# A change to a kernel

A Trainium2 kernel in Tile. Each change is traced through the code before it is run; then its result is given, and at the end why.

## The inputs

From the reference program:

~~~python
D_MODEL = 1024
BATCH = 1
SEQ = 2048
DEPTH = 1
HEAD_DIM = 64
RWKV_HEADS = 8
RWKV_WIDTH = RWKV_HEADS * HEAD_DIM
DECAY_LORA = 32
AAA_LORA = 32
ATTN_HEADS = 8
ATTN_WIDTH = ATTN_HEADS * HEAD_DIM
MIX_WIDTH = RWKV_WIDTH + ATTN_WIDTH
Q_RANK = 256
KV_RANK = 128
IDX_HEADS = 4
IDX_DIM = 64
TOPK_MAX = 256
Q_BLOCK = 128
NORM_EPS = 1e-6
LN_EPS = 1e-5
GN_EPS = 64e-5
SHIFT_SIZES = [RWKV_WIDTH, RWKV_WIDTH, RWKV_WIDTH, DECAY_LORA, AAA_LORA]
SHIFT_COLS = sum(SHIFT_SIZES)
IN_SIZES = [SHIFT_COLS, RWKV_WIDTH, Q_RANK, KV_RANK, IDX_DIM, IDX_HEADS, ATTN_WIDTH]
IN_COLS = sum(IN_SIZES)
SHIFT_SPLITS = np.cumsum(SHIFT_SIZES)[:-1].tolist()
IN_SPLITS = np.cumsum(IN_SIZES)[:-1].tolist()
kernel_name = "hymba_rwkv7_dsa_hybrid"
_drawn_inputs = setup_inputs
def setup_inputs(seed: int = 0) -> dict:
    key = jax.random.key(seed)
    ks = jax.random.split(key, 24)
    L = DEPTH
    f32 = jnp.float32
    nrm = lambda k, shape, scale: scale * jax.random.normal(k, shape, f32)
    gain = lambda k, shape: 1.0 + 0.05 * jax.random.normal(k, shape, f32)
    hd = (L, RWKV_HEADS, HEAD_DIM)
    return {
        "x": nrm(ks[0], (BATCH, SEQ, D_MODEL), 1.0),
        "norm_g": gain(ks[1], (L, D_MODEL)),
        "w_in": nrm(ks[2], (L, D_MODEL, IN_COLS), D_MODEL ** -0.5),
        "mu_shift": jax.random.uniform(ks[3], (L, SHIFT_COLS), f32),
        "w0": jax.random.uniform(ks[4], (L, RWKV_WIDTH), f32, -2.0, 2.0),
        "w_up": nrm(ks[5], (L, DECAY_LORA, RWKV_WIDTH), 0.5 * DECAY_LORA ** -0.5),
        "a0": nrm(ks[6], (L, RWKV_WIDTH), 0.5),
        "a_up": nrm(ks[7], (L, AAA_LORA, RWKV_WIDTH), 0.5 * AAA_LORA ** -0.5),
        "k_k": 0.85 + 0.05 * jax.random.normal(ks[8], hd, f32),
        "k_a": gain(ks[9], hd),
        "r_k": nrm(ks[10], hd, 0.1),
        "gn_g": gain(ks[11], hd),
        "gn_b": nrm(ks[12], hd, 0.02),
        "q_norm_g": gain(ks[13], (L, Q_RANK)),
        "kv_norm_g": gain(ks[14], (L, KV_RANK)),
        "w_uq": nrm(ks[15], (L, Q_RANK, ATTN_WIDTH), Q_RANK ** -0.5),
        "w_uk": nrm(ks[16], (L, ATTN_HEADS, KV_RANK, HEAD_DIM), KV_RANK ** -0.5),
        "w_uv": nrm(ks[17], (L, ATTN_HEADS, KV_RANK, HEAD_DIM), KV_RANK ** -0.5),
        "w_qidx": nrm(ks[18], (L, Q_RANK, IDX_HEADS * IDX_DIM), Q_RANK ** -0.5),
        "kidx_g": gain(ks[19], (L, IDX_DIM)),
        "kidx_b": nrm(ks[20], (L, IDX_DIM), 0.02),
        "w_out": nrm(ks[21], (L, MIX_WIDTH, D_MODEL), MIX_WIDTH ** -0.5),
        "final_g": gain(ks[22], (D_MODEL,)),
    }
def setup_inputs(seed=0):
    import zlib
    import numpy as np
    out = dict(_drawn_inputs(seed))
    spreads = {}
    factors = {'k_k': 200.0,
     'gn_g': 9.408,
     'gn_b': 24.479,
     'q_norm_g': 6.994,
     'kv_norm_g': 8.0,
     'kidx_g': 7.665,
     'kidx_b': 8.0,
     'w_up': 2.828,
     'k_a': 2.845,
     'r_k': 2.78}
    for name, (base, spread) in spreads.items():
        noise = np.random.default_rng([zlib.crc32(name.encode()), seed]).standard_normal(out[name].shape)
        drawn = base * np.exp(spread * noise) if base else spread * noise
        out[name] = __import__('jax').numpy.asarray(drawn.astype(out[name].dtype))
    for name, factor in factors.items():
        out[name] = (out[name] * factor).astype(out[name].dtype)
    return out
~~~

## The kernel

This version passes the check below. Parts that the changes do not touch are left out, as marked.

~~~python
from contextlib import ExitStack, contextmanager
import concourse.bass as bass
import concourse.tile as tile
from concourse import mybir
from concourse._compat import with_exitstack
F32 = mybir.dt.float32
F32R = mybir.dt.float32r
BF16 = mybir.dt.bfloat16
I32 = mybir.dt.int32
U16 = mybir.dt.uint16
F16 = mybir.dt.float16
AF = mybir.ActivationFunctionType
OP = mybir.AluOpType
AX = mybir.AxisListType
PSUM = bass.MemoryType.PSUM
T = 2048
D = 1024
NB = 16
NG = 4
KD = 8
HD = 64
NP = 4
TOPK = 256.0
BIG = 2.0 ** 100
STEPS = 12
LOW = -3.0e38
DEC = 0.6065306597126334
C_R, C_K, C_V, C_WD, C_GR, C_QD, C_KV, C_KI, C_WI, C_GA = (
    0, 512, 1024, 1536, 1600, 2112, 2368, 2496, 2560, 2564)
@with_exitstack
def kernel_body(ctx: ExitStack, tc: tile.TileContext, x, norm_g, w_in, mu_shift, w0, w_up, a0, a_up,
# ... lines 32 to 34 left out
    V, S, G, PE = nc.vector, nc.scalar, nc.gpsimd, nc.tensor
    dma = nc.sync.dma_start
    uid = [0]
    def nm(s):
        uid[0] += 1
        return f"{s}_{uid[0]}"
    consts = ctx.enter_context(tc.tile_pool(name="consts", bufs=1))
    def const(shape, dt, name):
        return consts.tile(shape, dt, name=name, tag=name)
    def dram(shape, dt, name):
        return tc.dram_tile(shape, dt, name=name)
# ... lines 46 to 56 left out
    def on_act(b):
        return b % 2 == 0
    ident = const([128, 128], F32, "ident")
    V.memset(ident, 1.0)
    G.affine_select(ident, ident, pattern=[[1, 128]], base=0, channel_multiplier=-1,
                    compare_op=OP.is_equal, fill=0.0)
# ... lines 63 to 72 left out
    def colvec(ap, n, name):
        t = const([128, n], F32, name)
        dma(t, ap.rearrange("(n p) -> p n", p=128))
        return t
# ... lines 77 to 102 left out
    def rpow(out_ap, in_ap):
        G.tensor_tensor(out_ap, in_ap, mhalf[:in_ap.shape[0], :in_ap.shape[-1]], op=OP.pow)
    def f32(ap):
        return ap.bitcast(F32)
    @contextmanager
    def later():
        old = tc.cur_priority
        tc.cur_priority = old + 1000000
        yield
        tc.cur_priority = old
    def pools(stack, name, side):
        return (stack.enter_context(tc.tile_pool(name=name, bufs=1, side=side, reuse_waits="tile")),
                stack.enter_context(tc.tile_pool(name=name + "p", bufs=1, side=side, space=PSUM, reuse_waits="tile")))
# ... lines 116 to 133 left out
    with tc.tile_pool(name="pB", bufs=1) as pb, tc.tile_pool(name="pBp", bufs=1, space=PSUM) as pbp:
        any_bad = pb.tile([128, 1], F32, name="any_bad", tag="any_bad")
        V.tensor_reduce(any_bad, bad, axis=AX.X, op=OP.max)
        rows = pbp.tile([1, 1], F32, name="rows", tag="rows")
        PE.matmul(rows, any_bad, ones1, start=True, stop=True)
        flag = pb.tile([1, 1], I32, name="flag", tag="flag")
        V.tensor_scalar(flag, rows, 0.5, None, op0=OP.is_gt)
# ... lines 141 to 143 left out
    if dbg:
        for n in dbg:
            v = locals().get(n)
            for i, t in enumerate(v if isinstance(v, list) else [v]):
# ... lines 148 to 151 left out
                o = nc.dram_tensor(f"dbg_{n}_{i}", list(t.shape), t.dtype, kind="ExternalOutput").ap()
                dma(o, t)
class NS:
    def __init__(self, d):
        self.__dict__.update(d)
def picker(e, tls, KI, wi_a, wi_s, fast):
    tc, dma, V, S, G, PE, f32, nm = e.tc, e.dma, e.V, e.S, e.G, e.PE, e.f32, e.nm
# ... lines 159 to 170 left out
        G.affine_select(cmask, cmask, pattern=[[-1, 128]], base=0, channel_multiplier=1,
                        compare_op=OP.is_ge, fill=LOW)
# ... lines 173 to 178 left out
    def queries(j):
# ... lines 180 to 186 left out
        for hp in range(2):
            pq = e.pss.tile([128, 2, 256], F32, name=nm("lg"), tag="lg", bufs=2)
# ... lines 189 to 199 left out
    def scores(b, qh, ql):
# ... lines 201 to 203 left out
        for c0 in range(0, n, 512):
            w = min(512, n - c0)
            wp = max(w, 256)
            for h in range(4):
                lg = e.pss.tile([128, 512], F32, name=nm("lg"), tag="lg", bufs=2)
# ... lines 209 to 223 left out
    def setup_fast():
        for i in range(STEPS + 1):
            V.memset(halves[:, i:i + 1], 0.5 ** (i + 1))
        V.memset(powers[:, 0:1], -1.0)
        V.memset(powers[:, 1:3], -2.0 / 3.0)
        for i in range(8):
            V.memset(iota8[:, i:i + 1], i + 1.0)
    def quick(b, xs, on_act):
        n = (b + 1) * 128
        TE = G if on_act else V
# ... lines 234 to 238 left out
        def col(i, w=1):
            return st[:, i:i + w]
# ... lines 241 to 245 left out
        V.tensor_reduce(col(0), vm, axis=AX.X, op=OP.min)
        V.tensor_reduce(col(1), vm, axis=AX.X, op=OP.max)
# ... lines 248 to 257 left out
        G.tensor_scalar(col(4, 2), col(2, 2) if on_act else col(0, 2), col(9), None, op0=OP.mult)
        G.tensor_tensor(col(4, 2), col(4, 2), col(6, 2), op=OP.mult)
# ... lines 260 to 279 left out
        V.max(out=col(32, 8), in_=xm[:, :n])
        G.tensor_scalar(col(28), col(27), -1.0, TOPK, op0=OP.mult, op1=OP.add)
        G.tensor_scalar(col(29), col(28), 8.0, None, op0=OP.min)
        V.scalar_tensor_tensor(col(40, 8), iota8, col(29), col(32, 8), op0=OP.is_equal, op1=OP.mult)
        V.tensor_reduce(col(30), col(40, 8), axis=AX.X, op=OP.add)
        th = col(30)
        V.tensor_scalar(col(40, 8), col(32, 8), th, 0.0, op0=OP.is_gt, op1=OP.add, accum_out=col(31))
        G.tensor_tensor(col(48), col(28), col(31), op=OP.subtract)
        G.tensor_scalar(col(49), col(48), -BIG, None, op0=OP.mult)
        G.tensor_scalar(col(50), col(48), 0.5, None, op0=OP.is_lt)
# ... lines 290 to 311 left out
        def col(i):
            return st[:, i:i + 1]
# ... lines 314 to 330 left out
        def rejected(cnt0, thr, res):
            c = st[:, cnt0:cnt0 + 16]
            if on_act:
                V.tensor_scalar(c, c, float(n), 0.5, op0=OP.add, op1=OP.mult)
            V.scalar_tensor_tensor(c, c, thr, c, op0=OP.is_lt, op1=OP.mult)
            V.tensor_reduce(col(res), c, axis=AX.X, op=OP.max)
# ... lines 337 to 344 left out
        V.tensor_tensor(col(40), col(39), col(37), op=OP.subtract)
        V.tensor_scalar(col(41), col(40), BIG, None, op0=OP.mult)
# ... lines 347 to 369 left out
    def choose(js):
        for j in js:
            qh, ql = queries(j)
            for b in (2 * j, 2 * j + 1):
                xs = scores(b, qh, ql)
                with e.later():
                    (quick if fast else exact)(b, xs, e.on_act(b))
                yield
    def setup():
        setup_s()
        if fast:
            setup_fast()
    return setup, choose
def again(env):
    e = NS(env)
    with ExitStack() as st:
        e.ps_, e.pss = e.pools(st, "pS", "left")
        def tls(shape, dt, tag, bufs=1):
            return e.ps_.tile(shape, dt, name=e.nm(tag), tag=tag, bufs=bufs)
        KI = tls([128, T], F32R, "KI")
# ... lines 390 to 402 left out
def phase_as(env):
    e = NS(env)
    nc, tc, pa, ps, dma, V, S, G, PE, f32, rpow, nm = (
        e.nc, e.tc, e.pa, e.ps, e.dma, e.V, e.S, e.G, e.PE, e.f32, e.rpow, e.nm)
    ident = e.ident
    def tl(shape, dt, tag, bufs=1):
        return pa.tile(shape, dt, name=nm(tag), tag=tag, bufs=bufs)
    def pst(shape, tag, bufs=1):
        return ps.tile(shape, F32, name=nm(tag), tag=tag, bufs=bufs)
    def t2(dt=F32):
        return tl([128, 512], dt, "t2", 6)
    def tls(shape, dt, tag, bufs=1):
        return e.ps_.tile(shape, dt, name=nm(tag), tag=tag, bufs=bufs)
    gb = tl([128, D], F32, "gb")
    dma(gb, bass.AP(tensor=e.norm_g.tensor, offset=e.norm_g.offset, ap=[[0, 128], [1, D]]))
    KI = tls([128, T], F32R, "KI")
# ... lines 419 to 424 left out
    def lora_weights():
        raw = tl([128, KD, 128], F32, "wraw", 1).rearrange("p a b -> p (a b)").rearrange("p (a b) -> p a b", a=2)
        V.memset(raw, 0.0)
        for s in (0, 64):
            dma(raw[s:s + 32, 0, :], e.w_up[0])
            dma(raw[s + 32:s + 64, 1, :], e.a_up[0])
        S.activation(w2s, raw, AF.Copy)
        V.tensor_tensor(w2s[64:128], raw[64:128], f32(w2s)[64:128], op=OP.subtract)
    def load_w(cols, pad=False):
        raw = tl([128, KD, 128], F32, "wraw", 1)
        src = e.w_in[0].rearrange("(k p) c -> p k c", p=128)
        if pad:
            G.memset(raw, 0.0)
        for t0, s0, w in cols:
            dma(raw[:, :, t0:t0 + w], src[:, :, s0:s0 + w])
        wh = tl([128, KD, 128], F32R, "wh", 3)
        wl = tl([128, KD, 128], F32R, "wl", 3)
        S.activation(wh, raw, AF.Copy)
        V.tensor_tensor(wl, raw, f32(wh), op=OP.subtract)
        return wh, wl
    XH, XL = {}, {}
    def x_group(g):
# ... lines 447 to 449 left out
        for tb in range(4 * g, 4 * g + 4):
# ... lines 451 to 458 left out
            for hf in range(2):
                pt = pst([128, 4, 128], "tr", 2)
                for k in range(4):
                    kk = hf * 4 + k
                    PE.transpose(pt[:, k], xt[:, kk * 128:(kk + 1) * 128], ident)
                sl = (slice(None), slice(hf * 4, hf * 4 + 4), slice((tb % 4) * 128, (tb % 4) * 128 + 128))
                S.activation(xh[sl], pt, AF.Copy)
                V.tensor_tensor(xl[sl], pt, f32(xh)[sl], op=OP.subtract)
# ... lines 467 to 469 left out
    def x_again(g):
        XH[g] = tl([128, KD, 512], F32R, "xh", 2)
        XL[g] = tl([128, KD, 512], F32R, "xl", 2)
        G.dma_start(XH[g], e.d_x[g - 2][0])
        G.dma_start(XL[g], e.d_x[g - 2][1])
    def proj(w, g):
        wh, wl = w
        pm = pst([128, 512], "pm", 3)
        for k in range(KD):
            PE.matmul(pm, wh[:, k], XH[g][:, k], start=k == 0, stop=False)
            PE.matmul(pm, wh[:, k], XL[g][:, k], start=False, stop=False)
            PE.matmul(pm, wl[:, k], XH[g][:, k], start=False, stop=k == KD - 1)
        return pm
    def shift(pm, blk, mu, om):
        m1 = tl([128, 513], F32, "m1", 1)
        G.tensor_copy(m1[:, 0:1], carry[:, blk:blk + 1])
        S.activation(m1[:, 1:513], pm, AF.Copy, scale=mu)
        xs = t2()
        V.scalar_tensor_tensor(xs, pm, om, m1[:, 0:512], op0=OP.mult, op1=OP.add)
        G.tensor_copy(carry[:, blk:blk + 1], m1[:, 512:513])
        return xs
    def row_rsqrt(sqs, ncol, scale, eps, floor=None):
        sm = pst([128, 512], "sm", 1)
        rhs = e.ones1 if ncol == 1 else e.ones2
        for tb in range(4):
            for i, sq in enumerate(sqs):
                PE.matmul(sm[:, tb * ncol:(tb + 1) * ncol], sq[:, tb * 128:(tb + 1) * 128], rhs,
                          start=i == 0, stop=i == len(sqs) - 1)
        ss = tl([128, 16], F32, "ss", 2)
        n = 4 * ncol
        if floor is None:
            V.tensor_scalar(ss[:, :n], sm[:, :n], scale, eps, op0=OP.mult, op1=OP.add)
        else:
            V.tensor_scalar(ss[:, :n], sm[:, :n], floor, None, op0=OP.max)
        rs = tl([128, 16], F32, "rs", 2)
        rpow(rs[:, :n], ss[:, :n])
        return rs
    def row_spread(rs, ncol):
        pb = pst([128, 512], "tr", 2)
        w = 128 // ncol
        if ncol == 2:
            rx = t2()
            V.tensor_copy(rx.rearrange("p (a b) -> p a b", b=w), rs[:, :8, None].to_broadcast([128, 8, w]))
        for tb in range(4):
            src = rs[:, tb:tb + 1].to_broadcast([128, 128]) if ncol == 1 else rx[:, tb * 128:tb * 128 + 128]
            PE.transpose(pb[:, tb * 128:(tb + 1) * 128], src, ident)
        return pb
    def split_store(t, dst, sl):
        h = t2(F32R)
        l = t2(F32R)
        S.activation(h, t, AF.Copy)
        V.tensor_tensor(l, t, f32(h), op=OP.subtract)
        dma(dst[0][sl], f32(h))
        dma(dst[1][sl], f32(l))
    def index_proj(g, ws):
        t = t2()
        S.activation(t[0:68], proj(ws[0], g)[0:68], AF.Copy)
        qr, sqs = [], []
        for j in range(2):
            pm = proj(ws[1 + j], g)
            qr.append(t2())
            S.activation(qr[j], pm, AF.Copy)
        return t, qr
    def index_group(g, t, qr):
        sqs = []
        for j in range(2):
            sqs.append(t2())
            S.activation(sqs[j], qr[j], AF.Square)
        rsq = row_rsqrt(sqs, 1, 1.0 / 256, 1e-6)
# ... lines 539 to 548 left out
        ve = tl([128, 4], F32, "bve", 2)
        V.tensor_scalar(ve, mv[:, :, 1], 1e-5, None, op0=OP.add)
        rpow(rs, ve)
        for k in range(4):
            V.tensor_scalar(kn[:, k], pt[:, k][:, None, :].to_broadcast([128, 2, 64]),
                            mv[:, k, 0:1], rs[:, k:k + 1], op0=OP.subtract, op1=OP.mult)
        pk = pst([128, 512], "tr", 2)
# ... lines 556 to 558 left out
        V.tensor_scalar(kf, pk, e.kig, e.kib, op0=OP.mult, op1=OP.add)
# ... lines 560 to 563 left out
        for k in range(4):
            PE.transpose(pt[:, k], t[64:68, k * 128:(k + 1) * 128], ident[64:68, 64:68])
        S.activation(wi_a[:, 4 * g:4 * g + 4], pt, AF.Abs, scale=0.5)
        S.activation(wi_s[:, 4 * g:4 * g + 4], pt, AF.Sign)
        pb = row_spread(rsq, 1)
        for j in range(2):
            V.scalar_tensor_tensor(qr[j], qr[j], e.qgc[:, j:j + 1], pb, op0=OP.mult, op1=OP.mult)
            split_store(qr[j], e.d_cq, (slice(None), j, slice(g * 512, g * 512 + 512)))
    def lora(pm, g):
        xs = shift(pm, 12, e.mu_w, e.om_w)
# ... lines 574 to 578 left out
        V.tensor_tensor(wl, xs, f32(wh), op=OP.subtract)
        def part(p, which, bias, dst):
            def finish():
                pl = pst([128, 512], "tr", 2)
                sl = slice(p * 128, p * 128 + 128)
                PE.matmul(pl, w2s[:, which, sl], wh, start=True, stop=False)
                PE.matmul(pl, w2s[:, which, sl], wl, start=False, stop=True)
                at = t2()
                S.activation(at, pl, AF.Sigmoid, bias=bias[:, p:p + 1])
                dma(dst[p][:, g * 512:g * 512 + 512], at)
            return finish
        return [part(p, *x) for p in range(NP) for x in ((1, e.a0c, e.d_a), (0, e.w0c, e.d_sw))]
    def latent(pm, g):
        t = t2()
# ... lines 593 to 596 left out
        def finish():
            pb = row_spread(rs, 1)
            V.scalar_tensor_tensor(t, t, e.kvgc, pb, op0=OP.mult, op1=OP.mult)
            split_store(t, e.d_ckT, (slice(None), slice(g * 512, g * 512 + 512)))
            pt = pst([128, 4, 128], "tr", 2)
            for k in range(4):
                PE.transpose(pt[:, k], t[:, k * 128:(k + 1) * 128], ident)
            h = t2(F32R)
            l = t2(F32R)
            pf = pt.rearrange("p a b -> p (a b)")
            S.activation(h, pf, AF.Copy)
            V.tensor_tensor(l, pf, f32(h), op=OP.subtract)
            dma(e.d_ck[0][:, 4 * g:4 * g + 4, :], f32(h).rearrange("p (a b) -> p a b", a=4))
            dma(e.d_ck[1][:, 4 * g:4 * g + 4, :], f32(l).rearrange("p (a b) -> p a b", a=4))
        return finish
    def keys(p):
        def job(pm, g):
# ... lines 614 to 616 left out
            sq = t2()
            S.activation(sq, ks, AF.Square, scale=e.kkc[:, p:p + 1])
            rs = row_rsqrt([sq], 2, None, None, floor=1e-24)
            def finish():
                pb = row_spread(rs, 2)
                kk = t2()
                V.scalar_tensor_tensor(kk, ks, e.kkc[:, p:p + 1], pb, op0=OP.mult, op1=OP.mult)
                dma(e.d_kk[p][:, gsl], kk)
            return finish
        return job
    def shifted(p, blk, dst):
        def job(pm, g):
            xs = shift(pm, blk + p, e.mu_r[:, blk + p:blk + p + 1], e.om_r[:, blk + p:blk + p + 1])
            dma(dst[p][:, g * 512:g * 512 + 512], xs)
        return job
    def gate(p, dst):
        def job(pm, g):
            sg = t2()
            S.activation(sg, pm, AF.Silu)
            dma(dst[p][:, g * 512:g * 512 + 512], sg)
        return job
    jobs = dict(kv=([(0, C_KV, 128)], latent), lora=([(0, C_WD, 64), (64, C_WD, 64)], lora))
    for p in range(NP):
        c = p * 128
        jobs.update({f"r{p}": ([(0, C_R + c, 128)], shifted(p, 0, e.d_r)), f"gr{p}": ([(0, C_GR + c, 128)], gate(p, e.d_gr)),
                     f"k{p}": ([(0, C_K + c, 128)], keys(p)), f"v{p}": ([(0, C_V + c, 128)], shifted(p, 8, e.d_v)),
                     f"ga{p}": ([(0, C_GA + c, 128)], gate(p, e.d_ga))})
    def visit(gs, rounds, nxt=()):
        late = []
        for i, names in enumerate(rounds):
            some = [(load_w(jobs[n][0]), jobs[n][1]) for n in names.split()]
            for gi, g in enumerate(gs):
                for w, job in some:
                    pm = proj(w, g)
# ... lines 651 to 654 left out
                    if f:
                        late += f if isinstance(f, list) else [f]
                if i == len(rounds) - 1:
                    while late:
                        late.pop(0)()
                    if nxt:
                        x_again(nxt[gi])
            yield
    def index_weights():
        ws = [load_w([(0, C_KI, 64), (64, C_WI, 4)], pad=True)]
        if not hasattr(e, "kig"):
            e.__dict__.update(e.vectors())
            env.update(e.__dict__)
        return ws + [load_w([(0, C_QD + j * 128, 128)]) for j in range(2)]
    def mix(*gens):
        while next(gens[0], gens) is not gens:
            for x in gens[1:]:
                next(x, None)
    order = (2, 3, 0, 1)
    x_group(2)
    ws = index_weights()
    for i, g in enumerate(order):
        t, qr = index_proj(g, ws)
        if i < 3:
# ... lines 679 to 690 left out
                       "v3 ga3"]), shares)
    for _ in shares:
        pass
def phase_r(env):
    e = NS(env)
    nc, tc, pa, ps, dma, V, S, G, PE, f32, rpow, nm, ident = (
        e.nc, e.tc, e.pr, e.psr, e.dma, e.V, e.S, e.G, e.PE, e.f32, e.rpow, e.nm, e.ident)
    C = 64
    NC = 4
    W = 2 * C
    NU = 2 * NC
    HALF = (slice(0, 64), slice(64, 128))
    def tl(shape, dt, tag, bufs=1):
        return pa.tile(shape, dt, name=nm(tag), tag=tag, bufs=bufs)
    def pst(shape, tag, bufs=1):
        return ps.tile(shape, F32, name=nm(tag), tag=tag, bufs=bufs)
    restart = tl([128, NC, C], F32, "restart")
    V.memset(restart, 1.0)
    V.memset(restart[:, :, 0:1], 0.0)
    mask = tl([128, 2, 2, C], F32, "mask")
    V.memset(mask, 1.0)
    for i in range(2):
        V.memset(mask[HALF[i], i, 0], -1.0)
        for hs in HALF:
            for m, op in ((0, OP.is_gt), (1, OP.is_ge)):
                G.affine_select(mask[hs, i, m], mask[hs, i, m], pattern=[[1, C]], base=0, channel_multiplier=-1,
                                compare_op=op, fill=0.0)
    hsum = tl([128, 2, 64], F32, "hsum")
    V.memset(hsum, 0.0)
    for h in range(2):
        V.memset(hsum[HALF[h], h], 1.0)
    SB = {}
    step = [0] * NP
    for p in range(NP):
        for i in range(2):
            SB[p, i] = tl([128, 2, 64], F32, f"S{p}{i}")
            G.memset(SB[p, i], 0.0)
    fl = lambda t: t.rearrange("p a b -> p (a b)")
    def prep(tq, i):
        sl = slice(tq * W, tq * W + W)
        u = NS(dict(ps=(i, 2 + i), sl=sl, i=i))
        ld = tl([128, 5, NC, C], F32, "ld", 2)
        u.vt = tl([128, 2, C + W], F32, "vt", 2)
        for g, p in enumerate(u.ps):
            dma(ld[:, :, 2 * g:2 * g + 2].rearrange("p i a b -> p i (a b)"), e.d_rw[p][:, :, sl])
            if tq:
                dma(u.vt[:, g], e.d_v[p][:, tq * W - C:tq * W + W])
            else:
                dma(u.vt[:, g, C:], e.d_v[p][:, sl])
        if not tq:
            G.memset(u.vt[:, :, 0:C], 0.0)
        sw, kk, a, r, k = (ld[:, n] for n in range(5))
        u.r = r
        half = [slice(2 * g, 2 * g + 2) for g in range(2)]
        L = tl([128, NC, C], F32, "L")
        V.tensor_tensor_scan(fl(L), fl(restart), fl(sw), 0.0, OP.mult, OP.add)
        eL = tl([128, NC, C + 1], F32, "eL")
        G.memset(eL[:, :, 0:1], 1.0)
        S.activation(eL[:, :, 1:], L, AF.Exp, scale=-DEC)
        S.activation(L, L, AF.Exp, scale=DEC)
        u.eC = tl([128, NC], F32, "eC", 4)
        G.tensor_copy(u.eC, eL[:, :, C])
        u.X = tl([128, NC, 2, C], F32, "X", 4)
        u.BK = tl([128, NC, 2, C], F32, "BK", 2)
        bp, kp = u.BK[:, :, i], u.BK[:, :, 1 - i]
        G.tensor_tensor(bp, kk, a, op=OP.mult)
        for p, hf in zip(u.ps, half):
            V.tensor_scalar(a[:, hf], a[:, hf], e.kac[:, p:p + 1], e.oka[:, p:p + 1], op0=OP.mult, op1=OP.add)
        V.tensor_tensor(k, k, a, op=OP.mult)
        V.tensor_tensor(kp, k, L, op=OP.mult)
        G.tensor_tensor(bp, bp, L, op=OP.mult)
        V.tensor_tensor(u.X[:, :, 0], kk, eL[:, :, 0:C], op=OP.mult)
        V.tensor_tensor(u.X[:, :, 1], r, eL[:, :, 1:], op=OP.mult)
        u.E = tl([128, 2, NC, 2 * C], F32, "E", 4)
        mk = mask[:, i].rearrange("p a b -> p (a b)")[:, None, :].to_broadcast([128, NC, 2 * C])
        for h in range(2):
            pe = pst([128, NC, 2 * C], "rp", 1)
            for c in range(NC):
                PE.matmul(pe[:, c], u.BK[HALF[h], c].rearrange("p a b -> p (a b)"),
                          u.X[HALF[h], c].rearrange("p a b -> p (a b)"), start=True, stop=True)
            V.tensor_tensor(u.E[:, h], pe, mk, op=OP.mult)
        for p, hf in zip(u.ps, half):
            V.scalar_tensor_tensor(r[:, hf], r[:, hf], e.rkc[:, p:p + 1], k[:, hf], op0=OP.mult, op1=OP.mult)
        return u
    def prep2(u):
        pb = pst([128, 2, W], "rp", 1)
        PE.matmul(fl(pb), fl(hsum), fl(u.r), start=True, stop=True)
        u.bv = tl([128, 2, W], F32, "bv", 4)
        V.tensor_tensor(u.bv, pb, u.vt[:, :, C:], op=OP.mult)
        u.BT = tl([128, NC, 128], F32, "BT", 4)
        u.SV = tl([128, NC, 128], F32, "SV", 4)
        G.memset(u.SV[HALF[u.i]], 0.0)
        pt = pst([128, NC, 128], "rp", 1)
        for c in range(NC):
            PE.transpose(pt[:, c], u.BK[:, c].rearrange("p a b -> p (a b)"), ident)
        S.activation(u.BT, pt, AF.Copy)
        pt = pst([128, NC, 128], "rp", 1)
        for c in range(NC):
            g, o = divmod(c, 2)
            if u.i:
                PE.transpose(pt[0:64, c], u.vt[:, g, (o + 1) * C:(o + 2) * C], ident)
            else:
                PE.transpose(pt[:, c], u.vt[:, g, o * C:o * C + 128], ident)
        hs = HALF[1 - u.i]
        S.activation(u.SV[hs], pt[hs], AF.Copy)
    def inverse(us):
        du = e.dram([2, 2, NU, 32, 32], F32, nm("du"))
        dx = e.dram([2, 2, NU, 32, 32], F32, nm("dx"))
        A = tl([128, 32, 32], F32, "A")
        for i, u in enumerate(us):
            for k in range(2):
                ps_ = slice(64 * i + k * 32, 64 * i + k * 32 + 32)
                dma(du[k, i].rearrange("u s t -> s u t"),
                    u.E[ps_, :, :, k * 32:k * 32 + 32].rearrange("s h c t -> s (h c) t"))
        for j in range(4):
            dma(A[32 * j:32 * j + 32], du.rearrange("k i u s t -> (k i u) s t"))
        Xr = tl([128, 8, 32], F32, "Xr")
        G.memset(Xr, 0.0)
        for j in range(4):
            G.memset(Xr.rearrange("p i t -> p (i t)")[32 * j:32 * j + 32, j:256:36], 1.0)
        tmp = tl([128, 8, 32], F32, "Xtmp")
        for s in range(31):
            m, w = s // 4 + 1, 31 - s
            G.tensor_tensor(tmp[:, :m, :w], Xr[:, :m, s:s + 1].to_broadcast([128, m, w]),
                            A[:, s:s + 1, s + 1:].to_broadcast([128, m, w]), op=OP.mult)
            G.tensor_tensor(Xr[:, :m, s + 1:], Xr[:, :m, s + 1:], tmp[:, :m, :w], op=OP.add)
        dv = dx.rearrange("k i u (r j) t -> j (k i u) r t", j=4)
        for j in range(4):
            dma(dv[j], Xr[32 * j:32 * j + 32])
        TT = tl([128, NU, 64], F32, "TT", 2)
        for i in range(2):
            G.memset(TT[64 * i + 32:64 * i + 64, :, 0:32], 0.0)
            for k in range(2):
                dma(TT[64 * i + 32 * k:64 * i + 32 * k + 32, :, k * 32:k * 32 + 32],
                    dx[k, i].rearrange("u s t -> s u t"))
        return TT
    def merge(us, TT):
        XT = tl([128, NU, 32], F32, "XT")
        pm = tl([128, NU, 32], F32, "pm")
        pp = pst([128, NU, 32], "ch0", 1)
        q = [slice(32 * n, 32 * n + 32) for n in range(4)]
        for i, u in enumerate(us):
            V.transpose(XT[q[2 * i]], TT[q[2 * i], :, 0:32])
            for v in range(NU):
                PE.matmul(pp[q[2 * i + 1], v], u.E[q[2 * i], v // NC, v % NC, 32:64], XT[q[2 * i], v],
                          start=True, stop=True)
            S.activation(pm[q[2 * i + 1]], pp[q[2 * i + 1]], AF.Copy)
        pq = pst([128, NU, 32], "ch1", 1)
        for i, u in enumerate(us):
            for v in range(NU):
                PE.matmul(pq[q[2 * i], v], pm[q[2 * i + 1], v], TT[q[2 * i + 1], v, 32:64], start=True, stop=True)
            S.activation(TT[q[2 * i], :, 32:64], pq[q[2 * i]], AF.Copy)
    def chain(us, TT, y, g, o):
        c = 2 * g + o
        ch = f"ch{g}"
        S0, S1 = [], []
        for u in us:
            p = u.ps[g]
            S0.append(SB[p, step[p] % 2])
            step[p] += 1
            S1.append(SB[p, step[p] % 2])
        flat = lambda t: t.rearrange("p a b -> p (a b)")
        def read(plane, tag):
            pr = pst([128, 128], tag, 1)
            for i, u in enumerate(us):
                for h in range(2):
                    PE.matmul(pr[HALF[i], HALF[h]], u.E[:, h, c, plane * C:plane * C + C], u.SV[:, c, HALF[h]],
                              start=h == 0, stop=False, skip_group_check=True)
                PE.matmul(pr[HALF[i]], u.X[:, c, plane], flat(S0[i]), start=False, stop=True, skip_group_check=True)
            return pr
        R = tl([128, 128], F32, "R", 2)
        V.tensor_copy(R, read(0, ch))
        pz = pst([128, 128], ch, 1)
        SP = []
        for i, u in enumerate(us):
            SP.append(tl([128, 2, 64], F32, "SP", 4))
            S.activation(SP[i], S0[i], AF.Copy, scale=u.eC[:, c:c + 1])
            for h in range(2):
                PE.matmul(pz[HALF[i], HALF[h]], TT[HALF[i], h * NC + c], R[HALF[i], HALF[h]], start=True, stop=True)
            S.activation(u.SV[HALF[i], c], pz[HALF[i]], AF.Copy, scale=-1.0)
        pS = pst([128, 2, 64], ch, 1)
        for i, u in enumerate(us):
            for h in range(2):
                PE.matmul(pS[HALF[h], i], u.BT[:, c, HALF[h]], u.SV[:, c, HALF[h]], start=True, stop=True)
            for h in range(2):
                hs = HALF[h]
                V.scalar_tensor_tensor(S1[i][hs, h], pS[hs, i], u.eC[hs, c:c + 1], SP[i][hs, h],
                                       op0=OP.mult, op1=OP.add)
        S.activation(y[:, c], read(1, "py"), AF.Copy)
    def tail(us, y):
        yv = y.rearrange("t c (h i) -> t (c h) i", h=2)
        st = tl([128, 3, NU], F32, "gst", 2)
        V.tensor_reduce(st[:, 0], yv, axis=AX.X, op=OP.add)
        V.tensor_scalar(st[:, 0], st[:, 0], 1.0 / 64, None, op0=OP.mult)
        bc = lambda a: a[:, :, None].to_broadcast([128, NU, 64])
        V.tensor_tensor(yv, yv, bc(st[:, 0]), op=OP.subtract)
        sq = tl([128, NU, 64], F32, "ysq")
        S.activation(sq, yv, AF.Square)
        V.tensor_reduce(st[:, 1], sq, axis=AX.X, op=OP.add)
        V.tensor_scalar(st[:, 1], st[:, 1], 1.0 / 64, 64e-5, op0=OP.mult, op1=OP.add)
        rpow(st[:, 2], st[:, 1])
        V.tensor_tensor(yv, yv, bc(st[:, 2]), op=OP.mult)
        pt = pst([128, NC, 2, C], "py", 1)
        for c in range(NC):
            PE.transpose(pt[:, c].rearrange("p a b -> p (a b)"), y[:, c], ident)
        for i, u in enumerate(us):
            yo = tl([128, 2, W], F32, "yo", 1)
            gr = tl([128, 2, W], F32, "gr")
            for g, p in enumerate(u.ps):
                dma(gr[:, g], e.d_gr[p][:, u.sl])
                S.activation(yo[:, g].rearrange("p (a b) -> p a b", a=2), pt[:, 2 * g:2 * g + 2, i], AF.Identity,
                             scale=e.gng[:, p:p + 1], bias=e.gnb[:, p:p + 1])
            G.tensor_tensor(yo, yo, u.bv, op=OP.add)
            G.tensor_tensor(yo, yo, gr, op=OP.mult)
            for g, p in enumerate(u.ps):
                dma(e.d_y[p][:, u.sl], yo[:, g])
    def prepare(n):
        us = [prep(n, i) for i in range(2)]
        TT = inverse(us)
        for u in us:
            prep2(u)
        return us, TT
    N = T // W
    nxt = prepare(0)
    for n in range(N):
        us, TT = nxt
        merge(us, TT)
        if n + 1 < N:
            nxt = prepare(n + 1)
        y = tl([128, NC, 128], F32, "y", 2)
        for o in range(2):
            for g in range(2):
                chain(us, TT, y, g, o)
        with e.later():
            tail(us, y)
def phase_t(env):
    e = NS(env)
    nc, tc, pa, ps, dma, V, S, G, PE, f32, rpow, nm, ident = (
        e.nc, e.tc, e.pa, e.ps, e.dma, e.V, e.S, e.G, e.PE, e.f32, e.rpow, e.nm, e.ident)
    QB = 2
    W = QB * 128
    def tl(shape, dt, tag, bufs=1):
        return pa.tile(shape, dt, name=nm(tag), tag=tag, bufs=bufs)
    def pst(shape, tag, bufs=1):
        return ps.tile(shape, F32, name=nm(tag), tag=tag, bufs=bufs)
    ckT = [tl([128, T], F32R, f"ckT{i}") for i in range(2)]
    ck = [tl([128, NB, 128], F32R, f"ck{i}") for i in range(2)]
    for i in range(2):
        G.dma_start(ckT[i], e.d_ckT[i])
        G.dma_start(ck[i], e.d_ck[i])
    tr = lambda: tl([128, 512], F32, "sc", 10)
    wuk = tr().rearrange("p (h d) -> p h d", h=8)
    dma(wuk, e.w_uk[0].rearrange("h r d -> r h d"))
# ... lines 944 to 947 left out
    dma(wuv, e.w_uv[0].rearrange("h r d -> r h d"))
    ukT = tr().rearrange("p (a b) -> p a b", a=NP)
    uqT = [tr().rearrange("p (a b) -> p a b", a=NP) for k in range(2)]
    pt = pst([128, 4, 128], "tr", 2)
    for p in range(NP):
        PE.transpose(pt[:, p], wuk[:, 2 * p:2 * p + 2].rearrange("p a b -> p (a b)"), ident)
    S.activation(ukT, pt, AF.Copy, scale=0.125)
    for k in range(2):
        pt = pst([128, 4, 128], "tr", 2)
        for p in range(NP):
            PE.transpose(pt[:, p], wuq[k][:, p * 128:p * 128 + 128], ident)
        S.activation(uqT[k], pt, AF.Copy)
    wch = tl([128, 2, 8, 128], F32R, "wch")
    wcl = tl([128, 2, 8, 128], F32R, "wcl")
    for k in range(2):
        for h in range(2):
            hs = slice(h * 64, h * 64 + 64)
            pt = pst([128, 4, 128], "tr", 2)
            for p in range(NP):
                PE.matmul(pt[:, p], uqT[k][hs, p], ukT[hs, p], start=True, stop=True)
            S.activation(wch[:, k, h::2], pt, AF.Copy)
            V.tensor_tensor(wcl[:, k, h::2], pt, f32(wch)[:, k, h::2], op=OP.subtract)
    uvh = tl([128, NP, 3, 64], F32R, "uvh")
    uvl = tl([128, NP, 3, 64], F32R, "uvl")
    for h in range(2):
        S.activation(uvh[:, :, 2 * h], wuv[:, h::2], AF.Copy)
# ... lines 974 to 978 left out
    G.affine_select(sel0, sel0, pattern=[[2, 2], [1, 2], [0, 64]], base=0, channel_multiplier=-1,
                    compare_op=OP.is_equal, fill=0.0)
# ... lines 981 to 983 left out
    def group(g):
        gsl = slice(g * W, g * W + W)
        cqs[g] = []
        for i in range(2):
            c = tl([128, 2, W], F32R, f"cq{i}", 1)
            G.dma_start(c, e.d_cq[i][:, :, gsl])
            cqs[g].append(c)
    def mask_in(g):
        for qb in range(QB * g, QB * g + QB):
            mks[qb] = tl([128, T], BF16, "mk", 3)
            dma(mks[qb][:, :(qb + 1) * 128], e.d_mask[qb])
    def onto(g, p):
        if p == 0:
            group(g)
        cq = cqs[g]
        qh = tl([128, 2, W], F32R, "qh", 2)
        ql = tl([128, 2, W], F32R, "ql", 2)
        pq = pst([128, 2, W], "om", 1)
        for h in range(2):
            for k in range(2):
                PE.matmul(pq[:, h], wch[:, k, 2 * p + h], cq[0][:, k], start=k == 0, stop=False)
                PE.matmul(pq[:, h], wch[:, k, 2 * p + h], cq[1][:, k], start=False, stop=False)
                PE.matmul(pq[:, h], wcl[:, k, 2 * p + h], cq[0][:, k], start=False, stop=k == 1)
        S.activation(qh, pq, AF.Copy)
        V.tensor_tensor(ql, pq, f32(qh), op=OP.subtract)
        return qh, ql
    def attend(g, p, qh, ql):
        gsl = slice(g * W, g * W + W)
        oh = tl([128, 2, W], F32R, "oh", 1)
        ol = tl([128, 2, W], F32R, "ol", 1)
        sums = tl([128, QB, 2], F32, "sums", 2)
        rs = tl([128, QB, 2, 2], F32R, "rs", 2)
        sums4 = tl([128, QB, 2, 4], F32, "sums4", 2)
        for q in range(QB):
# ... lines 1018 to 1020 left out
            PR = []
            for h in range(2):
                parts = []
                mx = tl([128, 8], F32, "mx", 4)
                for nt, c0 in enumerate(range(0, n, 512)):
                    w = min(512, n - c0)
                    wp = max(w, 256)
                    pS = pst([128, 512], "s", 1)
                    PE.matmul(pS[:, :wp], qh[:, h, qs], ckT[0][:, c0:c0 + wp], start=True, stop=False)
                    PE.matmul(pS[:, :wp], qh[:, h, qs], ckT[1][:, c0:c0 + wp], start=False, stop=False)
                    PE.matmul(pS[:, :wp], ql[:, h, qs], ckT[0][:, c0:c0 + wp], start=False, stop=True)
                    sc = tl([128, 512], F32, "sc", 10)
                    V.tensor_tensor_reduce(out=sc[:, :w], in0=pS[:, :w], in1=mks[qb][:, c0:c0 + w],
                                           scale=1.0, scalar=LOW, op0=OP.add, op1=OP.max,
                                           accum_out=mx[:, nt:nt + 1])
                    parts.append((sc, w))
                nt = len(parts)
                V.tensor_reduce(mx[:, 4:5], mx[:, :nt], axis=AX.X, op=OP.max, negate=True)
                for i, (sc, w) in enumerate(parts):
                    S.activation(sc[:, :w], sc[:, :w], AF.Exp, bias=mx[:, 4:5], accum_out=sums4[:, q, h, i:i + 1])
                V.tensor_reduce(sums[:, q, h:h + 1], sums4[:, q, h, :nt], axis=AX.X, op=OP.add)
                PR.append(parts)
            po = pst([128, 2, 128], "om", 1)
            for kb in range(0, qb + 1, 2):
                m = min(2, qb + 1 - kb)
                pt = pst([128, 2, 2, 128], "tr", 2)
                for i in range(m):
                    for h in range(2):
                        PE.transpose(pt[:, i, h], PR[h][(kb + i) // 4][0][:, (kb + i) % 4 * 128:(kb + i) % 4 * 128 + 128], ident)
                th = tl([128, 2, 2, 128], F32R, "pth", 2)
                tw = tl([128, 2, 2, 128], F32R, "ptl", 2)
                S.activation(th[:, :m], pt[:, :m], AF.Copy)
                V.tensor_tensor(tw[:, :m], pt[:, :m], f32(th)[:, :m], op=OP.subtract)
                pof = po.rearrange("p a b -> p (a b)")
                for i in range(m):
                    rh = th[:, i].rearrange("p a b -> p (a b)")
                    PE.matmul(pof, ck[0][:, kb + i], rh, start=kb + i == 0, stop=False)
                    PE.matmul(pof, ck[1][:, kb + i], rh, start=False, stop=False)
                for i in range(m):
                    rl = tw[:, i].rearrange("p a b -> p (a b)")
                    PE.matmul(pof, ck[0][:, kb + i], rl, start=False, stop=kb + i == qb)
            S.activation(oh[:, :, qs], po, AF.Copy)
            V.tensor_tensor(ol[:, :, qs], po, f32(oh)[:, :, qs], op=OP.subtract)
        V.reciprocal(sums, sums)
        S.activation(rs[:, :, 0], sums, AF.Copy)
        V.tensor_tensor(rs[:, :, 1], sums, f32(rs)[:, :, 0], op=OP.subtract)
        pf = pst([128, 2, W], "om", 1)
        rsT, pb, pv = pf[0:4, 1], pf[:, 0], pf[:, 1]
        for q in range(QB):
            PE.transpose(rsT[:, q * 128:q * 128 + 128], f32(rs)[:, q].rearrange("p a b -> p (a b)"), ident)
        rh = tl([4, W], F32R, "rh", 1)
        S.activation(rh, rsT, AF.Copy)
        PE.matmul(pb, sel, rh, start=True, stop=True)
        ga = tl([128, W], F32, "ga", 1)
        dma(ga, e.d_ga[p][:, gsl])
        V.tensor_tensor(ga, ga, pb, op=OP.mult)
        for h in range(2):
            uh = uvh[:, p, h:h + 2].rearrange("p a b -> p (a b)")
            ul = uvl[:, p, h:h + 2].rearrange("p a b -> p (a b)")
            PE.matmul(pv, uh, oh[:, h], start=h == 0, stop=False)
            PE.matmul(pv, uh, ol[:, h], start=False, stop=False)
            PE.matmul(pv, ul, oh[:, h], start=False, stop=h == 1)
        V.tensor_tensor(ga, ga, pv, op=OP.mult)
        dma(e.d_y[4 + p][:, gsl], ga)
    items = [(g, p) for g in range(T // W) for p in range(NP)]
    nxt = onto(*items[0])
    for i, (g, p) in enumerate(items):
        if p == 0:
            mask_in(g)
        cur = nxt
        if i + 1 < len(items):
            nxt = onto(*items[i + 1])
        attend(g, p, *cur)
def phase_w(env):
    e = NS(env)
    nc, tc, pa, ps, dma, V, S, G, PE, f32, rpow, nm, ident = (
        e.nc, e.tc, e.pa, e.ps, e.dma, e.V, e.S, e.G, e.PE, e.f32, e.rpow, e.nm, e.ident)
    def tl(shape, dt, tag, bufs=1):
        return pa.tile(shape, dt, name=nm(tag), tag=tag, bufs=bufs)
    def pst(shape, tag, bufs=1):
        return ps.tile(shape, F32, name=nm(tag), tag=tag, bufs=bufs)
# ... lines 1102 to 1111 left out
    for tb in range(NB):
# ... lines 1113 to 1119 left out
        V.tensor_tensor(yl, yr, f32(yh), op=OP.subtract)
        xr = tl([128, D], F32, "xr", 1)
        dma(xr, e.x[0, ts, :])
        for hf in range(2):
            ds = slice(hf * 512, hf * 512 + 512)
            po = pst([128, 512], "po", 3)
            for m in range(8):
                PE.matmul(po, yh[:, m], wh[:, m, ds], start=m == 0, stop=False)
                PE.matmul(po, yh[:, m], wl[:, m, ds], start=False, stop=False)
            for m in range(8):
                PE.matmul(po, yl[:, m], wh[:, m, ds], start=False, stop=m == 7)
            V.tensor_tensor(xr[:, ds], po, xr[:, ds], op=OP.add)
        st = tl([128, 4], F32, "st", 3)
        S.activation(yl.rearrange("p a b -> p (a b)"), xr, AF.Square, accum_out=st[:, 0:1])
# ... lines 1134 to 1137 left out
_INS = ['x', 'norm_g', 'w_in', 'mu_shift', 'w0', 'w_up', 'a0', 'a_up', 'k_k', 'k_a', 'r_k', 'gn_g', 'gn_b',
        'q_norm_g', 'kv_norm_g', 'w_uq', 'w_uk', 'w_uv', 'w_qidx', 'kidx_g', 'kidx_b', 'w_out', 'final_g']
_OUTS = [((1, 2048, 1024), 'float32')]
def kernel(**inputs):
    import numpy as _np
    import concourse.bacc as _bacc
    import concourse.tile as _tile
    from concourse import mybir as _mybir
    from concourse.bass_utils import run_bass_kernel_spmd as _run
    nc = _bacc.Bacc("TRN2", target_bir_lowering=False, num_devices=1)
    arrays, args = {}, []
    for name in _INS:
        a = _np.ascontiguousarray(inputs[name])
        arrays[f"in_{name}_dram"] = a
        args.append(nc.dram_tensor(f"in_{name}_dram", a.shape, _mybir.dt.from_np(a.dtype), kind="ExternalInput").ap())
    for i, (shape, dtype) in enumerate(_OUTS):
        dt = _mybir.dt.from_np(_np.dtype(dtype))
        args.append(nc.dram_tensor(f"out_{i}_dram", shape, dt, kind="ExternalOutput").ap())
    with _tile.TileContext(nc, schedule_with_timeline_sim=True) as tc:
        kernel_body(tc, *args)
    r = _run(nc, [arrays], core_ids=[0])
    return r.results[0]["out_0_dram"]
~~~

## The check

Each version is built for the chip and then run in the instruction-level simulator with its race detector on. The run must end, and the outputs must be finite and agree with the reference within bounds. A version can fail by a data race, a semaphore race, a deadlock, NaN or inf, wrong values, a read of memory that it has not written, or a refusal by the build. The simulator fills memory that was never written with NaN and refuses most reads of bytes that still belong to an earlier tile. Tile gives a tile its slot at its first write; tiles of one tag take their slots in the order in which the code first writes them, while other ready work may be reordered; a deadlock over slots is found when the kernel is built. The race detector takes semaphore waits and drains, with what follows from them, as order. Queue order serves between TensorE's matmuls and transposes, except in the row-tile case below; on another engine it does not order a compute instruction's write after an earlier compute instruction's read, whatever the distance. It also counts as data races, when nothing orders them, two engines on one PSUM bank and 32-partition quadrant, reads included; two matmuls from different row tiles of one tiling mode into one bank and quadrant; and two Pool instructions in which different Q7 cores both read or both write the same 16 partitions, the cores being counted from each operand's start partition. A wait on an engine's compute instruction covers its earlier compute instructions. Most reads of SBUF or PSUM bytes last written under another tensor's name are refused, padding included.

## Change 1, to the kernel above

~~~diff
--- before.py
+++ after.py
@@ -700,6 +700,7 @@
     W = 2 * C
     NU = 2 * NC
     HALF = (slice(0, 64), slice(64, 128))
+    ORDER = mybir.DependencyInfo(mybir.DependencyClass.NoSync, mybir.DependencyReason.DATA)
     def tl(shape, dt, tag, bufs=1):
         return pa.tile(shape, dt, name=nm(tag), tag=tag, bufs=bufs)
     def pst(shape, tag, bufs=1):
@@ -719,14 +720,12 @@
     V.memset(hsum, 0.0)
     for h in range(2):
         V.memset(hsum[HALF[h], h], 1.0)
-    SB = {}
-    step = [0] * NP
-    for p in range(NP):
-        for i in range(2):
-            SB[p, i] = tl([128, 2, 64], F32, f"S{p}{i}")
-            G.memset(SB[p, i], 0.0)
+    SB = []
+    for j in range(2):
+        SB.append(tl([128, 2, 2, 64], F32, f"S{j}"))
+        G.memset(SB[j], 0.0)
     fl = lambda t: t.rearrange("p a b -> p (a b)")
-    def prep(tq, i):
+    def prep(tq, i, eC):
         sl = slice(tq * W, tq * W + W)
         u = NS(dict(ps=(i, 2 + i), sl=sl, i=i))
         ld = tl([128, 5, NC, C], F32, "ld", 2)
@@ -748,7 +747,7 @@
         G.memset(eL[:, :, 0:1], 1.0)
         S.activation(eL[:, :, 1:], L, AF.Exp, scale=-DEC)
         S.activation(L, L, AF.Exp, scale=DEC)
-        u.eC = tl([128, NC], F32, "eC", 4)
+        u.eC = eC[:, i]
         G.tensor_copy(u.eC, eL[:, :, C])
         u.X = tl([128, NC, 2, C], F32, "X", 4)
         u.BK = tl([128, NC, 2, C], F32, "BK", 2)
@@ -780,6 +779,8 @@
         u.BT = tl([128, NC, 128], F32, "BT", 4)
         u.SV = tl([128, NC, 128], F32, "SV", 4)
         G.memset(u.SV[HALF[u.i]], 0.0)
+        bk = u.BK.rearrange("p c a b -> p c (a b)")
+        G.tensor_tensor(bk, bk, u.eC[:, :, None].to_broadcast([128, NC, 2 * C]), op=OP.mult)
         pt = pst([128, NC, 128], "rp", 1)
         for c in range(NC):
             PE.transpose(pt[:, c], u.BK[:, c].rearrange("p a b -> p (a b)"), ident)
@@ -827,7 +828,7 @@
     def merge(us, TT):
         XT = tl([128, NU, 32], F32, "XT")
         pm = tl([128, NU, 32], F32, "pm")
-        pp = pst([128, NU, 32], "ch0", 1)
+        pp = pst([128, NU, 32], "ch", 1)
         q = [slice(32 * n, 32 * n + 32) for n in range(4)]
         for i, u in enumerate(us):
             V.transpose(XT[q[2 * i]], TT[q[2 * i], :, 0:32])
@@ -835,48 +836,47 @@
                 PE.matmul(pp[q[2 * i + 1], v], u.E[q[2 * i], v // NC, v % NC, 32:64], XT[q[2 * i], v],
                           start=True, stop=True)
             S.activation(pm[q[2 * i + 1]], pp[q[2 * i + 1]], AF.Copy)
-        pq = pst([128, NU, 32], "ch1", 1)
+        pq = pst([128, NU, 32], "ch", 1)
         for i, u in enumerate(us):
             for v in range(NU):
                 PE.matmul(pq[q[2 * i], v], pm[q[2 * i + 1], v], TT[q[2 * i + 1], v, 32:64], start=True, stop=True)
             S.activation(TT[q[2 * i], :, 32:64], pq[q[2 * i]], AF.Copy)
-    def chain(us, TT, y, g, o):
-        c = 2 * g + o
-        ch = f"ch{g}"
-        S0, S1 = [], []
-        for u in us:
-            p = u.ps[g]
-            S0.append(SB[p, step[p] % 2])
-            step[p] += 1
-            S1.append(SB[p, step[p] % 2])
-        flat = lambda t: t.rearrange("p a b -> p (a b)")
+    def chain(us, TT, eC, y, n, o):
+        j = (2 * n + o) % 2
+        S0, S1 = SB[j], SB[1 - j]
+        slots = [(i, g, h) for g in range(2) for h in range(2) for i in range(2)]
         def read(plane, tag):
-            pr = pst([128, 128], tag, 1)
-            for i, u in enumerate(us):
-                for h in range(2):
-                    PE.matmul(pr[HALF[i], HALF[h]], u.E[:, h, c, plane * C:plane * C + C], u.SV[:, c, HALF[h]],
-                              start=h == 0, stop=False, skip_group_check=True)
-                PE.matmul(pr[HALF[i]], u.X[:, c, plane], flat(S0[i]), start=False, stop=True, skip_group_check=True)
+            pr = pst([128, 2, 128], tag, 1)
+            first = {}
+            for i, g, h in slots:
+                m = PE.matmul(pr[HALF[i], g, HALF[h]], us[i].X[HALF[h], 2 * g + o, plane], S0[HALF[h], i, g],
+                              start=i not in first, stop=False, skip_group_check=True)
+                if i in first:
+                    tc.add_manual_dep(m.ins, first[i].ins.name, ORDER, reason="first of its half")
+                else:
+                    first[i] = m
+            for i, g, h in slots:
+                m = PE.matmul(pr[HALF[i], g, HALF[h]], us[i].E[:, h, 2 * g + o, plane * C:plane * C + C],
+                              us[i].SV[:, 2 * g + o, HALF[h]], start=False, stop=True, skip_group_check=True)
+                tc.add_manual_dep(m.ins, first[i].ins.name, ORDER, reason="first of its half")
             return pr
-        R = tl([128, 128], F32, "R", 2)
-        V.tensor_copy(R, read(0, ch))
-        pz = pst([128, 128], ch, 1)
-        SP = []
+        R = tl([128, 2, 128], F32, "R", 2)
+        V.tensor_copy(R, read(0, "ch"))
+        SP = tl([128, 2, 2, 64], F32, "SP", 2)
+        V.tensor_tensor(SP, S0, eC.rearrange("p i (g o) -> p i g o", o=2)[:, :, :, o:o + 1].to_broadcast([128, 2, 2, 64]),
+                        op=OP.mult)
+        pz = pst([128, 2, 128], "ch", 1)
+        for i, g, h in slots:
+            PE.matmul(pz[HALF[i], g, HALF[h]], TT[HALF[i], h * NC + 2 * g + o], R[HALF[i], g, HALF[h]],
+                      start=True, stop=True)
         for i, u in enumerate(us):
-            SP.append(tl([128, 2, 64], F32, "SP", 4))
-            S.activation(SP[i], S0[i], AF.Copy, scale=u.eC[:, c:c + 1])
-            for h in range(2):
-                PE.matmul(pz[HALF[i], HALF[h]], TT[HALF[i], h * NC + c], R[HALF[i], HALF[h]], start=True, stop=True)
-            S.activation(u.SV[HALF[i], c], pz[HALF[i]], AF.Copy, scale=-1.0)
-        pS = pst([128, 2, 64], ch, 1)
-        for i, u in enumerate(us):
-            for h in range(2):
-                PE.matmul(pS[HALF[h], i], u.BT[:, c, HALF[h]], u.SV[:, c, HALF[h]], start=True, stop=True)
-            for h in range(2):
-                hs = HALF[h]
-                V.scalar_tensor_tensor(S1[i][hs, h], pS[hs, i], u.eC[hs, c:c + 1], SP[i][hs, h],
-                                       op0=OP.mult, op1=OP.add)
-        S.activation(y[:, c], read(1, "py"), AF.Copy)
+            S.activation(u.SV[HALF[i], o::2], pz[HALF[i]], AF.Copy, scale=-1.0)
+        pS = pst([128, 2, 2, 64], "ch", 1)
+        for i, g, h in slots:
+            PE.matmul(pS[HALF[h], i, g], us[i].BT[:, 2 * g + o, HALF[h]], us[i].SV[:, 2 * g + o, HALF[h]],
+                      start=True, stop=True)
+        V.tensor_tensor(S1, pS, SP, op=OP.add)
+        S.activation(y[:, o::2], read(1, "py"), AF.Copy)
     def tail(us, y):
         yv = y.rearrange("t c (h i) -> t (c h) i", h=2)
         st = tl([128, 3, NU], F32, "gst", 2)
@@ -905,22 +905,22 @@
             for g, p in enumerate(u.ps):
                 dma(e.d_y[p][:, u.sl], yo[:, g])
     def prepare(n):
-        us = [prep(n, i) for i in range(2)]
+        eC = tl([128, 2, NC], F32, "eC", 2)
+        us = [prep(n, i, eC) for i in range(2)]
         TT = inverse(us)
         for u in us:
             prep2(u)
-        return us, TT
+        return us, TT, eC
     N = T // W
     nxt = prepare(0)
     for n in range(N):
-        us, TT = nxt
+        us, TT, eC = nxt
         merge(us, TT)
         if n + 1 < N:
             nxt = prepare(n + 1)
         y = tl([128, NC, 128], F32, "y", 2)
         for o in range(2):
-            for g in range(2):
-                chain(us, TT, y, g, o)
+            chain(us, TT, eC, y, n, o)
         with e.later():
             tail(us, y)
 def phase_t(env):
@@ -998,7 +998,7 @@
         cq = cqs[g]
         qh = tl([128, 2, W], F32R, "qh", 2)
         ql = tl([128, 2, W], F32R, "ql", 2)
-        pq = pst([128, 2, W], "om", 1)
+        pq = pst([128, 2, W], "om", 2)
         for h in range(2):
             for k in range(2):
                 PE.matmul(pq[:, h], wch[:, k, 2 * p + h], cq[0][:, k], start=k == 0, stop=False)
@@ -1040,7 +1040,7 @@
                     S.activation(sc[:, :w], sc[:, :w], AF.Exp, bias=mx[:, 4:5], accum_out=sums4[:, q, h, i:i + 1])
                 V.tensor_reduce(sums[:, q, h:h + 1], sums4[:, q, h, :nt], axis=AX.X, op=OP.add)
                 PR.append(parts)
-            po = pst([128, 2, 128], "om", 1)
+            po = pst([128, 2, 128], "om", 2)
             for kb in range(0, qb + 1, 2):
                 m = min(2, qb + 1 - kb)
                 pt = pst([128, 2, 2, 128], "tr", 2)
@@ -1064,7 +1064,7 @@
         V.reciprocal(sums, sums)
         S.activation(rs[:, :, 0], sums, AF.Copy)
         V.tensor_tensor(rs[:, :, 1], sums, f32(rs)[:, :, 0], op=OP.subtract)
-        pf = pst([128, 2, W], "om", 1)
+        pf = pst([128, 2, W], "om", 2)
         rsT, pb, pv = pf[0:4, 1], pf[:, 0], pf[:, 1]
         for q in range(QB):
             PE.transpose(rsT[:, q * 128:q * 128 + 128], f32(rs)[:, q].rearrange("p a b -> p (a b)"), ident)
~~~

### Trace

1. The hunks, in order.
- `ORDER`: a NoSync dependency record for manual edges.
- `SB`: eight [128,2,64] state tiles become two [128,2,2,64] tiles, tags `S0`, `S1`, zeroed by GpSimd; `step` goes; `prep` takes `eC`.
- `u.eC = eC[:, i]`: a view of a shared tile.
- `prep2`: GpSimd multiplies `u.BK` in place by `u.eC` before the transposes.
- `merge`: `pp` and `pq` share PSUM tag `ch`, one slot.
- `chain`: both `g` in one call; `pr`, `pz`, `pS` are 256 fp32 columns; the state matmul is split per `h` with K=64; `SP` and `S1` use `tensor_tensor`.
- `prepare` allocates `eC` [128,2,4], two slots; the loop calls `chain(us, TT, eC, y, n, o)`.
- `phase_t`: three tiles of tag `om` go from one slot to two.

2. State tiles. `j = (2 * n + o) % 2` equals `o`. Trip (0,0) reads SB[0] and writes SB[1]; (0,1) reads SB[1] and writes SB[0]; the last, (15,1), does the same. Each pair `p = i + 2g` advances once per call, as `step[p]` did. Index `S0[HALF[h], i, g]` matches `pS[HALF[h], i, g]`. Both tiles are fully set by `G.memset(SB[j], 0.0)`, and `V.tensor_tensor(S1, pS, SP, ...)` rewrites all 128 × 256 elements. The eight slots cover every element of `pS`: h picks partitions, (i, g) the columns. No unwritten read here.

3. The `eC` tile. `G.tensor_copy(u.eC, eL[:, :, C])` writes half `i`; both halves are written in `prepare` before any `chain` reads the whole tile. `prepare(n+1)` writes while tile n is live, which takes two slots; tile n+2 is first written in trip n+1, after the chains of n in code order. `bufs=2` suffices. The view `p i (g o) -> p i g o` at `o` gives column `c = 2g+o` per (i, g), the old `u.eC[:, c]`.

4. The fold into `BK`. Does scaling `BK` spoil `u.E`? The matmuls in `prep` read `u.BK` before the in-place write in code order, and Tile places a wait for that write-after-read. After the transpose, `BT[:, c, HALF[h]]` has the key channel as its column, which becomes the output partition of `pS`. Scaling row p of `BK[:, c]` by `eC[p, c]` thus equals the old `pS * u.eC[hs, c]`. The operands are SBUF, start at partition 0, on GpSimd: legal, with each Q7 core on its own 16 partitions. The values agree with the old formula.

5. Tag `ch` with one slot. In `merge`: `pp` is written by matmuls, read by `S.activation(pm...)`; `pq` matmuls read `pm`, which comes from `pp`'s readers. Those readers need nothing from `pq`, so `pp` releases and `pq` takes the slot. In `chain`: `pr` is read by `V.tensor_copy(R, ...)`, then `pz` by the two `S.activation(u.SV...)`, then `pS` by the add. Each tile's readers precede the next tile's first write in code order. No cycle over slots. Each tile is 256 × 4 = 1024 bytes, within a 2 KiB bank.

6. Written-bits in `read`. `slots` runs i fastest, then h, then g: (0,0,0), (1,0,0), (0,0,1), (1,0,1), (0,1,0), (1,1,0), (0,1,1), (1,1,1). The first two carry `start=True`, on partitions 0-63 and 64-127. The Trainium skill, "PSUM — Partial Sum Buffer", states that such a matmul clears the bits of the whole bank on the quadrants it writes, and that a later matmul without the flag overwrites where the bit is clear. So the other six overwrite their own column ranges (0-63, 64-127, 128-191, 192-255), and the `E` matmuls add once each. The manual edges keep the clearing matmul first. In program order the sums are right: the old K=128 product against a block-diagonal state equals the two K=64 products.

7. Row tiles in `read`. The new line is `PE.matmul(pr[HALF[i], g, HALF[h]], us[i].X[HALF[h], 2 * g + o, plane], S0[HALF[h], i, g], ...)`. The operands start at partition 64·h with K=64; the output starts at partition 64·i with M=64. The Trainium skill, "TensorE: Matmul & The Clock Gate", states that the row position comes from the operands' start partition and the column position from the output's. So:
- slot (0,0,0): row tile 0, output partitions 0-63, columns 0-63;
- slot (1,0,0): row tile 0, partitions 64-127;
- slot (0,0,1): row tile 64, partitions 0-63, columns 64-127;
- slot (1,0,1): row tile 64, partitions 64-127.
Slots one and three are both 64×64 tiles, come from different row tiles, and write the same bank on quadrants 0 and 1. The old code had no such pair: `u.X[:, c, plane]` and `u.E[:, h, c, ...]` both spanned 128 rows.

8. Is that pair ordered? The only edge is `tc.add_manual_dep(m.ins, first[i].ins.name, ORDER, ...)`, of class NoSync, which fixes issue order and carries no semaphore. Both write the one tile `pr`, and Tile gives two TensorE writes in one bank queue order only. The check does not accept queue order across row tiles. Could an indirect wait order them? Slot one waits on `X`, `S0` and the release of `ch`; slots two and three need `us[1].X` and `S0`, all produced before slot one and not derived from it. Nothing between them waits on TensorE's completion of slot one. The PSUM page of the Trainium skill also records that two writes from different row tiles of one tiling mode into one bank and quadrant raise a collision. The pair is an unordered bank conflict, first met at n=0, o=0, `read(0, "ch")`, and again in every `read`, including `read(1, "py")`.

9. Other matmul groups. `pz`: row tile `HALF[i]` writes partitions `HALF[i]`, so different row tiles land on different quadrants. `pS`: K=128 throughout, one row tile. `merge`: `pp` has row 0 to quadrant 1 and row 64 to quadrant 3; `pq` has row 32 to quadrant 0 and row 96 to quadrant 2; between `pp` and `pq` the slot release passes through ScalarE waits. These close.

10. Strided views. `u.SV[HALF[i], o::2]` is [64,2,128] against `pz[HALF[i]]`, index g to c = o+2g. `y[:, o::2]` likewise. `read(0)` uses `SV[HALF[i], c]` while still zero from `G.memset`, and `read(1)` follows the write. `V.tensor_tensor(S1, pS, SP)` has one PSUM input; `SP` has two SBUF inputs both from partition 0, with three free dims.

11. PSUM space. `phase_r` drops from `rp`, `ch0`, `ch1`, `py` (4 banks) to 3. `phase_t` goes from `tr` 2 + `s` 1 + `om` 1 = 4 to 5 banks, each `om` tile at most 2 × 256 × 4 = 2048 bytes. The lines of `kernel_body` that open the pools together are left out; if the two phases coexist the sum stays 8. More `om` slots remove no wait on a live tile.

12. Weighing. Values, slots and coverage hold. The fault of steps 7 and 8 is likely present on any schedule, since no dependency puts a wait between the h=0 and h=1 state matmuls into one half of `pr`. No printed line points to an earlier refusal by the build. The forecast is a data race, a PSUM bank conflict across row tiles in the first `read`.

Verdict before the run: it fails with a data race (chance of passing: 6 in 100).

### Result

The version failed with a data race.

~~~text
PsumBankConflict: PSUM bank conflict (core 0): PE WRITE(py_1318_7861) and the earlier PE WRITE(py_1318_7861) both use PSUM bank 7, partitions 64-95, and nothing orders them: the earlier instruction is PE instruction #3352 and engine PE is only synchronized with PE instructions through #3341. PSUM collision: two Tensor Engine matmuls from different row tiles (stationary operands at SBUF partitions 0 and 64, tiling mode 64x64) write the same PSUM bank quadrant (partitions 64-127 and 64-127) without ordering. The PE array runs different row tiles of one tiling mode concurrently; on trn2 this is NRT error 1004 (PSUM_COLLISION) at 4 or more fp32 columns per matmul and silently wrong sums at 1-2 columns.
Prior Instruction I-7863 :  PE Matmult wait:S[DVE_49]>=1136 out=[dt.float32@py_1318_7861_set+16384:[[256, 64], [1, 64]]] in=[dt.float32@S0_1232_7354_set+128:[[256, 64], [1, 64]], dt.float32@X_1248_7412_set+64:[[512, 64], [1, 64]]] start_tensor_calc=True stop_tensor_calc=False tile_size=(64, 64) tile_position=(0, 64) 
Current Instruction I-7865 :  PE Matmult out=[dt.float32@py_1318_7861_set+16448:[[256, 64], [1, 64]]] in=[dt.float32@S0_1232_7354_set+16512:[[256, 64], [1, 64]], dt.float32@X_1248_7412_set+32832:[[512, 64], [1, 64]]] start_tensor_calc=False stop_tensor_calc=False tile_size=(64, 64) tile_position=(64, 64) 
~~~

## Trying a fix

Steps 7 and 8 found it: I-7863 (position (0, 64)) and I-7865 ((64, 64)) are the h=0 and h=1 state matmuls of i=1, g=0 into one `py` tile. PE is synchronized only through #3341, short of #3352. A block-diagonal state restores K=128 without another bank.

~~~diff
--- before.py
+++ after.py
@@ -723,5 +723,5 @@
     SB = []
     for j in range(2):
-        SB.append(tl([128, 2, 2, 64], F32, f"S{j}"))
+        SB.append(tl([128, 2, 2, 128], F32, f"S{j}"))
         G.memset(SB[j], 0.0)
     fl = lambda t: t.rearrange("p a b -> p (a b)")
@@ -849,6 +849,6 @@
             pr = pst([128, 2, 128], tag, 1)
             first = {}
-            for i, g, h in slots:
-                m = PE.matmul(pr[HALF[i], g, HALF[h]], us[i].X[HALF[h], 2 * g + o, plane], S0[HALF[h], i, g],
+            for g, i in ((0, 0), (0, 1), (1, 0), (1, 1)):
+                m = PE.matmul(pr[HALF[i], g], us[i].X[:, 2 * g + o, plane], S0[:, i, g],
                               start=i not in first, stop=False, skip_group_check=True)
                 if i in first:
@@ -863,7 +863,9 @@
         R = tl([128, 2, 128], F32, "R", 2)
         V.tensor_copy(R, read(0, "ch"))
-        SP = tl([128, 2, 2, 64], F32, "SP", 2)
-        V.tensor_tensor(SP, S0, eC.rearrange("p i (g o) -> p i g o", o=2)[:, :, :, o:o + 1].to_broadcast([128, 2, 2, 64]),
-                        op=OP.mult)
+        SP = tl([128, 2, 2, 64], F32, "SP", 1)
+        ev = eC.rearrange("p i (g o) -> p i g o", o=2)
+        for hs in HALF:
+            V.tensor_tensor(SP[hs], S0[hs, :, :, hs], ev[hs, :, :, o:o + 1].to_broadcast([64, 2, 2, 64]),
+                            op=OP.mult)
         pz = pst([128, 2, 128], "ch", 1)
         for i, g, h in slots:
@@ -876,5 +878,6 @@
             PE.matmul(pS[HALF[h], i, g], us[i].BT[:, 2 * g + o, HALF[h]], us[i].SV[:, 2 * g + o, HALF[h]],
                       start=True, stop=True)
-        V.tensor_tensor(S1, pS, SP, op=OP.add)
+        for hs in HALF:
+            V.tensor_tensor(S1[hs, :, :, hs], pS[hs], SP[hs], op=OP.add)
         S.activation(y[:, o::2], read(1, "py"), AF.Copy)
     def tail(us, y):
~~~

Every matmul of `read` now spans 128 rows, so no two row tiles meet in `pr`; off-diagonal blocks stay zero from the memset. The two state tiles take 4096 bytes per partition, as the eight old ones did; one `SP` slot offsets the larger `R`. Its next write already needs the state that its last reader makes. The remaining risks are the half-partition strided views and a fault hidden in the new Pool multiply; both look small. Chance of passing: 85 in 100.

The patched version passed the check.

The run confirms that, with K=128 throughout `read`, the check passes; the version was not run on a chip. This cures the fault and adds no wait in `read`. It gives up the K=64 split and the single `SP` and `S1` operations. "Its next write already needs the state that its last reader makes" is false of the first half: that write reads only partitions 0-63, so one slot adds a wait for the second add. No run tested the slot alone. Separate banks per h would also keep the row tiles apart, but `ch` and `py` would then take two more banks, and the printed lines do not show that PSUM has room for them.

## Why change 1 failed

The message states the deciding rule: different row tiles of one tiling mode run concurrently. The Trainium skill, "PSUM — Partial Sum Buffer", agrees: with 64 columns a chip would raise error 1004, so it is harmed too (not run). The `ORDER` edge is NoSync and fixes issue order only. The original kernel was protected by its K=128 operands, `u.X[:, c, plane]` and `flat(S0[i])`.

The trace in hindsight. The forecast was right. Steps 7 and 8 decided it. Step 8 is false in naming `read(0, "ch")` as the place where it is first met, though the operands fit its o=0: the message reports a `py` tile, so `read(1, "py")`, plane 1, and the i=1 pair on partitions 64-127, not slots one and three. Step 12 repeats it as "in the first `read`". Step 8 also has slot three, (0,0,1), read `us[1].X`; with i=0 it reads `us[0].X`. Step 6 counts columns 0-63 among the ranges that the other six matmuls overwrite; the first two write those, and the other six write only 64-127, 128-191 and 192-255. None of these slips touches the fault. Step 11 left open, for want of the `kernel_body` lines, whether the two phases hold PSUM together; the version was built and ran up to the race, so its PSUM space sufficed. The patched version's pass bears out steps 2 to 5, 9 and 10 where it left their lines unchanged.

To carry over. When a K=128 matmul is split into K=64 pieces whose operands start at different partitions, check whether the pieces write the same PSUM bank and quadrant with no wait between them. A NoSync edge or queue order does not keep row tiles of one tiling mode apart in one bank and quadrant.
